# A change to a kernel

A Trainium2 kernel in Tile. Each change is traced through the code before it is run; then its result is given, and at the end why.

## The inputs

From the reference program:

~~~python
D_MODEL = 1024
BATCH = 1
SEQ = 256
DEPTH = 2
HEAD_DIM = 64
GRID_W = 64
Q_BLOCK = 128
EPS = 1e-6
NEG_BIG = -1e30
F_MIN = 1e-6
A_HEADS = 6
A_KV_HEADS = 2
ROPE_THETA = 10000.0
B_HEADS = 4
B_KEY_DIM = 64
B_CHUNK = 64
C_HEADS = 6
C_KV_HEADS = 2
C_BRANCHES = ((128, 1), (512, 4), (2048, 16))
D_FF = 2816
CONV_W = 3
A_W = A_HEADS * HEAD_DIM
B_W = B_HEADS * HEAD_DIM
B_K = B_HEADS * B_KEY_DIM
C_W = C_HEADS * HEAD_DIM
MIX_W = A_W + B_W + C_W
SPLITS = (A_W, A_KV_HEADS * HEAD_DIM, A_KV_HEADS * HEAD_DIM,
          B_K, B_K, B_K, B_W, B_W,
          C_W, C_KV_HEADS * HEAD_DIM, C_KV_HEADS * HEAD_DIM)
IN_W = sum(SPLITS)
CONV_CH = 512
CONV_K = 3
FOX_HEADS = 8
FOX_WIDTH = FOX_HEADS * HEAD_DIM
EVEN_IN = 3 * CONV_CH + 3 * FOX_WIDTH + FOX_HEADS
NSA_GROUPS = 4
NSA_HPG = 4
NSA_HEADS = NSA_GROUPS * NSA_HPG
NSA_WIDTH = NSA_HEADS * HEAD_DIM
NSA_KV = NSA_GROUPS * HEAD_DIM
CMP_LEN = 32
CMP_STRIDE = 16
SLC_LEN = 64
SLC_TOPN = 16
WINDOW = 512
SLC_QCHUNK = 16
def setup_inputs(seed=0):
    out = dict(first_inputs(seed))
    for name, value in second_inputs(seed + 1).items():
        if name != "x":
            out[name + "_2"] = value
    return out
def setup_inputs(seed=0):
    import zlib
    import numpy as np
    out = dict(_drawn_inputs(seed))
    spreads = {}
    factors = {'norm_g': 4.089,
     'a_q_norm': 8.0,
     'a_k_norm': 8.0,
     'b_out_norm': 8.0,
     'c_q_norm': 8.0,
     'c_k_norm': 8.0,
     'conv_b': 5.767,
     'ada_b_2': 5.015,
     'norm_g_2': 2.739,
     'even_q_g_2': 56.248,
     'even_k_g_2': 56.525,
     'odd_b_gate_2': 64.0,
     'odd_q_g_2': 47.817,
     'odd_k_g_2': 43.206,
     'odd_cmp_pos_2': 50.295,
     'rel_table_2': 26.28,
     'even_b_f_2': 30.912,
     'odd_cmp_w1_2': 3.312,
     'odd_cmp_w2_2': 2.738,
     'peer_w_q_2': 3.102,
     'peer_keys_2': 3.149,
     'peer_u_2': 3.807,
     'peer_v_2': 3.122}
    for name, (base, spread) in spreads.items():
        noise = np.random.default_rng([zlib.crc32(name.encode()), seed]).standard_normal(out[name].shape)
        drawn = base * np.exp(spread * noise) if base else spread * noise
        out[name] = jnp.asarray(drawn.astype(out[name].dtype))
    for name, factor in factors.items():
        out[name] = (out[name] * factor).astype(out[name].dtype)
    return out
~~~

## The kernel

This version passes the check below. Parts that the changes do not touch are left out, as marked.

~~~python
from contextlib import ExitStack
from itertools import chain
import math
import numpy as np
import concourse.bass as bass
import concourse.tile as tile
from concourse import mybir
from concourse.masks import make_identity
F32 = mybir.dt.float32
F32R = mybir.dt.float32r
BF16 = mybir.dt.bfloat16
I32 = mybir.dt.int32
# ... lines 13 to 15 left out
OP = mybir.AluOpType
AX = mybir.AxisListType
PSUM = bass.MemoryType.PSUM
S = 256
D = 1024
NCH = 8
EPS = 1e-6
NEG = -1e30
# ... lines 24 to 82 left out
def _even_w_in(w):
    parts = [w[:, 1536:2048], w[:, 2048:2560]]
    for j in range(4):
        for o in (512, 1024, 0):
            parts.append(w[:, o + j * 128 : o + j * 128 + 128])
# ... lines 88 to 93 left out
def _odd_w_in(w):
    parts = [w[:, 1024:1280], w[:, 1280:1536], w[:, 1536:1792], w[:, 2048:2304]]
    for h in _NSA_HEADS:
        parts.append(_hd(w, 0, h))
# ... lines 98 to 105 left out
def _vectors(i):
    cols = []
    at = [0]
    def put(name, a):
        a = np.ascontiguousarray(a, dtype=np.float32)
        assert a.shape[0] == 128
        VEC[name] = (at[0], a.shape[1])
        at[0] += a.shape[1]
        cols.append(a)
    for l in range(2):
        put(f"ada_b{l}", _cols(i["b_ada"][l]))
        put(f"ng{l}0", _cols(i["norm_g"][l, 0]))
        put(f"ng{l}1", _cols(i["norm_g"][l, 1]))
# ... lines 119 to 123 left out
        put(f"lb{l}", np.concatenate([i["b_lb"][0, l].reshape(4, 64), i["b_lb"][1, l].reshape(4, 64)], axis=1).T)
# ... lines 125 to 127 left out
    VEC["split"] = (at[0], 0)
    for l in range(2):
        put(f"ada_b{2 + l}", _cols(i["ada_b_2"][l]))
        put(f"ng{2 + l}0", _cols(i["norm_g_2"][l, 0]))
        put(f"ng{2 + l}1", _cols(i["norm_g_2"][l, 1]))
        if l == 0:
            VEC["split"] = (VEC["split"][0], at[0])
# ... lines 135 to 146 left out
def _constants():
    c = {}
    sel = np.zeros((128, 12, 32), np.float32)
    for ch in range(12):
        sel[:64, ch, 2 * ch] = 1
        sel[64:, ch, 2 * ch + 1] = 1
    c["c_sel"] = sel.reshape(128, 384)
    c["c_selT"] = np.ascontiguousarray(sel.transpose(2, 1, 0)).reshape(32, 1536)
# ... lines 155 to 167 left out
    c["c_rope"] = np.concatenate([np.concatenate([cos, cos]), np.concatenate([sin, sin])], axis=1)
# ... lines 169 to 175 left out
    c["c_dil"] = np.concatenate(strips, axis=1)
    a = np.arange(128)
    masks = [(a[:, None] == a[None, :])]
    for lv in range(7):
        m = 1 << lv
        same = (a[:, None] // (2 * m)) == (a[None, :] // (2 * m))
        masks.append(same & ((a[:, None] // m) != (a[None, :] // m)))
    c["c_lev"] = np.concatenate(masks, axis=1).astype(np.float32)
# ... lines 184 to 203 left out
    c["c_iota"] = np.broadcast_to(np.arange(128, dtype=np.float32)[None, :], (128, 128)).copy()
    return c
def _arrays(i):
# ... lines 207 to 210 left out
    for l in range(2):
        a[f"ada{l}"] = _ada(i["w_ada"][l])
        a[f"win{l}"], a[f"wv{l}"] = _first_w_in(i["w_in"][l])
# ... lines 214 to 217 left out
        a[f"ada{2 + l}"] = _ada(i["ada_w_2"][l])
# ... lines 219 to 236 left out
    a.update(_constants())
    return {k: np.ascontiguousarray(v) for k, v in a.items()}
class Prog:
    def __init__(self, tc, A, out, first=0, last=8):
        self.tc, self.nc, self.A, self.out = tc, tc.nc, A, out
        self.first, self.last = first, last
        self.wn = 0
        self.ada = []
        self.due, self.pace = 0.0, 0.0
# ... lines 246 to 252 stand in the diff
            kw["space"] = space
        if side is not None:
            kw["side"] = side
        return self.tc.tile_pool(name=name, bufs=bufs, reuse_waits="tile", **kw)
    def vec(self, name, k=None):
        o, n = VEC[name]
        o -= self.vec0
        return self.vecs[:, o : o + n] if k is None else self.vecs[:, o + k : o + k + 1]
    def background(self, pace=None):
        self.due += self.pace if pace is None else pace
        while self.due >= 1.0 and self.ada:
            self.due -= 1.0
            self.ada_step()
# ... lines 266 to 274 left out
    def step(self):
        g = self.side[0]
        try:
            next(g)
        except StopIteration:
            self.side.pop(0)
    def drain(self, pace=0.0):
        while self.side:
            n = len(self.side)
            self.step()
# ... lines 285 to 299 stand in the diff
            out=raw, in0=raw, in1=self.csil[1], scale=1.0, scalar=0.0,
            op0=OP.mult, op1=OP.add, accum_out=self.mods[l][:, o : o + 1])
    def need(self, l, k):
        while self.ada and self.ada[0] < (l, 8 * k + 8):
            self.ada_step()
    def split(self, raw, shape, tag="w"):
        nc = self.nc
        hi = self.slot(shape, F32R, "whi", 1)
        lo = self.slot(shape, F32R, "wlo", 1)
        nc.scalar.copy(hi, raw)
        self.behind(nc.vector.tensor_sub(lo, raw, hi), self.hold)
        return hi, lo
# ... lines 312 to 323 left out
    def load(self, src, shape):
        raw = self.slot(shape, F32, "raw", 0)
        self.nc.sync.dma_start(raw, src)
        return raw
    def psum(self, es, mm, mi, att):
# ... lines 329 to 333 left out
        if att:
            self.at = es.enter_context(self.pool(name=f"at{self.pn}", bufs=att, space=PSUM))
    def bank(self):
        return self.mm.tile([128, 512], F32, name="mm", tag="mm")
    def short(self):
        return [self.mi.tile([128, 512], F32, name="mi", tag="mi") for _ in range(2)]
    def bank2(self):
        return self.bank().rearrange("p (a b)->p a b", a=2)
    def behind(self, ins, prev):
        if prev is not None:
            self.tc.add_manual_dep(ins.ins, prev.ins.name,
                                   mybir.DependencyInfo(mybir.DependencyClass.NoSync, mybir.DependencyReason.DATA),
                                   reason="order")
    def mm3(self, ps, w, x, start, stop):
        nc = self.nc
        (wh, wl), (xh, xl) = w, x
        a = nc.tensor.matmul(ps, wh, xh, start=start, stop=False)
        nc.tensor.matmul(ps, wh, xl, start=False, stop=False)
        return a, nc.tensor.matmul(ps, wl, xh, start=False, stop=stop)
    def gemm(self, w, blocks, x, consume, kc=8, early=None):
        blocks = list(blocks)
        if early is not None and self.pre is not None:
            n = EARLY[self.st]
            self.gemm_early(w, blocks[:n], consume, early)
            blocks = blocks[n:]
        for b in blocks:
            p = self.bank()[:, 0:S]
            self.gemm_block(p, w, b, x, kc)
            consume(b, p)
    def gemm_block(self, p, w, b, x, kc, first=True, last=True):
        k = 0
        while k < kc:
            kn = min(8, kc - k)
            raw = self.load(w[b][:, k * 128 : (k + kn) * 128].rearrange("p (k n)->p k n", n=128), [128, kn, 128])
            wh, wl = self.split(raw, [128, kn, 128])
            for q in range(kn):
                self.mm3(p, (wh[:, q, :], wl[:, q, :]), (x[0][:, k + q, :], x[1][:, k + q, :]),
                         first and k + q == 0, last and k + q == kc - 1)
            k += kn
            self.between()
    def gemm_early(self, w, blocks, consume, more):
        nc = self.nc
        more = list(more)
        xa, y, chunk = self.pre
# ... lines 378 to 385 stand in the diff
                    p = more.pop(0) if more and n + m >= 4 - len(more) else self.bank()
# ... lines 387 to 393 stand in the diff
            t = self.sq.tile([128, S + 2], F32, name="ev", tag="ev", bufs=2)
            nc.vector.tensor_mul(t[:, 0:S], p[:, 0:S], y)
            nc.scalar.copy(t[:, S : S + 2], p[:, S : S + 2])
            nc.scalar.activation(t[:, 0:S], t[:, 0:S], AF.Identity, bias=t[:, S : S + 1])
            consume(b, t[:, 0:S])
            while done < NCH * (n + 1) // len(blocks):
# ... lines 400 to 405 stand in the diff
        for i in range(4):
            raw = self.load(w[i].rearrange("p (k n)->p k n", n=512), [128, 2, 512])
            wh, wl = self.split(raw, [128, 2, 512])
            for q in range(2):
                k = 2 * i + q
                for tb in range(2):
                    t = slice(tb * 128, tb * 128 + 128)
                    self.mm3r(ps[tb], (hi[:, k, t], lo[:, k, t]), (wh[:, q, :], wl[:, q, :]), k == 0, k == 7)
            self.between()
        for tb in range(2):
            nc.scalar.copy(V[:, tb, :], ps[tb])
    def mm3r(self, ps, w, x, start, stop):
        self.mm3(ps, w, x, start, stop)
    def rsqrt(self, pool, src, P, N, inv_n, tag):
# ... lines 420 to 422 left out
        nc.scalar.activation(y, src, AF.Abs_reciprocal_sqrt, bias=self.eps[:P, 0:1], scale=inv_n)
        nc.vector.tensor_scalar(out=v, in0=src, scalar1=inv_n, scalar2=EPS, op0=OP.mult, op1=OP.add)
        nc.vector.scalar_tensor_tensor(out=u, in0=y, scalar=-0.5, in1=y, op0=OP.mult, op1=OP.mult)
        nc.vector.tensor_mul(u, u, v)
        self.scaled = nc.vector.scalar_tensor_tensor(out=y, in0=u, scalar=1.5, in1=y, op0=OP.add, op1=OP.mult)
        return y
    def open_scratch(self):
        self.ns = ExitStack()
        self.nn = getattr(self, "nn", 0) + 1
        self.sq = self.ns.enter_context(self.pool(name=f"np{self.nn}", bufs=1, side="right"))
        self.pairs[1] = tuple(self.sq.tile([128, NCH, S + 2], F32R, name=f"pair1{c}") for c in "hl")
    def close_scratch(self):
        self.ns.close()
    def open_x(self, es, src):
        self.xn = getattr(self, "xn", 0) + 1
        self.xp = es.enter_context(self.pool(name=f"x{self.xn}", bufs=1, side="right"))
        self.X = self.xp.tile([128, NCH, S], F32, name="X")
        self.nc.scalar.dma_start(self.X, src.rearrange("p (c t)->p c t", c=NCH))
    def mod_part(self, l, k):
        nc = self.nc
        self.need(l, k)
        t = self.cp.tile([128, 8], F32, name=f"mp{l}{k}")
        nc.vector.tensor_add(t, self.mods[l][:, 8 * k : 8 * k + 8], self.vec(f"ada_b{l}")[:, 8 * k : 8 * k + 8])
        if k in (1, 4):
            nc.vector.scalar_tensor_tensor(out=t, in0=t, scalar=1.0, in1=self.vec(f"ng{l}{k // 4}"),
                                           op0=OP.add, op1=OP.mult)
        return t
    def pair(self, n):
        hi, lo = self.pairs[n]
        return hi[:, :, 0:S], lo[:, :, 0:S]
    def prepare(self, l, which):
# ... lines 454 to 456 left out
        hi, lo = self.pairs[which]
        bb = b.unsqueeze(2).to_broadcast([128, 8, 2])
        nc.scalar.copy(hi[:, :, S : S + 2], bb)
        nc.vector.tensor_sub(lo[:, :, S : S + 2], bb, hi[:, :, S : S + 2])
        ps = self.ssp.tile([128, 512], F32, name="ss", tag="ss")
        self.ahead = (a, b, ps[:, 0:S], (hi, lo))
    def square(self, c):
        nc = self.nc
        sq = self.sq.tile([128, S], F32, name="sq", tag="sq", bufs=2)
        nc.scalar.activation(sq, self.X[:, c, :], AF.Square)
        nc.tensor.matmul(self.ahead[2], self.ones, sq, start=(c == 0), stop=(c == NCH - 1))
# ... lines 468 to 473 stand in the diff
        if first:
            a = self.mod_part(l, 1 + 3 * which)
            b = self.mod_part(l, 0 + 3 * which)
            ps = self.ssp.tile([128, 512], F32, name="ss", tag="ss")
            self.ahead = (a, b, ps[:, 0:S], None)
            for c in range(NCH):
                self.square(c)
        a, b, ss, xa = self.ahead
        self.ahead = None
        y = self.rsqrt(self.sq, ss, 128, S, 1.0 / D, "rs")
        hi, lo = self.h = self.pair(1 - which)
        def chunk(c):
            t = self.sq.tile([128, S], F32, name="sq", tag="sq", bufs=2)
            nc.vector.scalar_tensor_tensor(out=t, in0=self.X[:, c, :], scalar=a[:, c : c + 1], in1=y,
                                           op0=OP.mult, op1=OP.mult)
            nc.scalar.activation(hi[:, c, :], t, AF.Identity, bias=b[:, c : c + 1])
            nc.vector.scalar_tensor_tensor(out=lo[:, c, :], in0=t, scalar=b[:, c : c + 1],
                                           in1=hi[:, c, :], op0=OP.add, op1=OP.subtract)
        if first:
            for c in range(NCH):
                chunk(c)
        self.pre = None if first else (xa, y, chunk)
    def residual(self, gate, nxt=None):
        nc = self.nc
        if nxt is not None:
            self.prepare(*nxt)
        def consume(b, p):
# ... lines 501 to 517 stand in the diff
    def head_bc(self, rstd, nh, c):
        ps = self.mi.tile([128, 512], F32, name="mi", tag="mi")
        self.nc.tensor.matmul(ps[:, 0:S], self.selT[:nh, c, :], rstd, start=True, stop=True)
        return ps[:, 0:S]
    def probs_T(self, pool, P0, P1, causal):
        nc = self.nc
        pt = self.mi.tile([128, 2, S], F32, name="mi", tag="mi")
        T = pool.tile([128, 2, S], F32, name="PT", tag="PT", bufs=2)
        nc.tensor.transpose(pt[:, 0, 0:128], P0[:, 0:128], self.ident)
        nc.tensor.transpose(pt[:, 0, 128:256], P1[:, 0:128], self.ident)
        if not causal:
            nc.tensor.transpose(pt[:, 1, 0:128], P0[:, 128:256], self.ident)
        nc.tensor.transpose(pt[:, 1, 128:256], P1[:, 128:256], self.ident)
        if causal:
            nc.scalar.copy(T.rearrange("p a b->p (a b)")[:, 0:256], pt.rearrange("p a b->p (a b)")[:, 0:256])
            nc.scalar.copy(T[:, 1, 128:256], pt[:, 1, 128:256])
        else:
            nc.scalar.copy(T, pt)
        return T
    def split_o(self, p, hi, lo, c):
        nc = self.nc
        nc.scalar.copy(hi[:, c, :], p)
# ... lines 540 to 557 stand in the diff
            g = big.tile([128, 2, S], F32, name="g")
            qg = big.tile([128, 8, S], F32, name="qg")
            V = big.tile([128, 2, 512], F32, name="V")
            ss = {}
            cg = big.tile([128, 1], F32, name="cg")
            nc.vector.tensor_scalar(out=cg, in0=self.vec(f"cqg{l}"), scalar1=0.125, scalar2=None, op0=OP.mult)
            def consume(b, p):
                if b < 4:
                    nc.scalar.activation(f[:, b, :], p, AF.Sigmoid)
                elif b < 6:
                    for e in range(2):
                        h = 2 * (b - 4) + e
                        src = p[64 * e : 64 * e + 64, :]
                        nc.scalar.copy(q[0:64, h, :], src)
                        nc.vector.tensor_copy(q[64:128, h, :], src)
                elif b < 8:
                    ss["silu"] = nc.scalar.activation(g[:, b - 6, :], p, AF.Silu)
                else:
                    c = b - 8
                    s = (self.vec(f"aqg{l}") if c < 3 else self.vec(f"akg{l}") if c == 3 else
                         cg if c < 7 else self.vec(f"ckg{l}"))
                    sq = wk.tile([128, S], F32, name="hsq", tag="hsq")
                    nc.scalar.activation(sq, p, AF.Square)
                    nc.scalar.activation(qg[:, c, :], p, AF.Copy, scale=s)
                    if c % 4 == 0:
                        ss[c // 4] = self.head_ss(8)
                    nc.tensor.matmul(ss[c // 4], self.sel[:, c % 4, :], sq, start=(c % 4 == 0), stop=(c % 4 == 3))
            oh, ol = self.pair(0)
            def attend(mixer):
                q0 = 4 * mixer
                vo = 384 * mixer
                rstd = self.rsqrt(wk, ss[mixer], 8, S, 1.0 / 64, "Kt")
                swap = list(range(16, 32)) + list(range(16))
                for n in (3, 0, 1, 2):
                    c = q0 + n
                    bc = self.head_bc(rstd, 8, n)
                    if mixer == 0:
                        sh = wk.tile([128, S], F32, name="rsh", tag="rsh")
                        nc.vector.stream_shuffle(sh, qg[:, c, :], swap)
                        nc.gpsimd.tensor_mul(sh, sh, rope[:, 1, :])
                        nc.vector.tensor_mul(qg[:, c, :], qg[:, c, :], rope[:, 0, :])
# ... lines 599 to 602 left out
                for c in range(3):
                    o = self.at.tile([128, S], F32, name="o", tag="o")
                    for hf in range(2):
# ... lines 606 to 610 left out
                        sp = self.at.tile([128, 2, S], F32, name="s", tag="s", bufs=2)
                        Pm = wk.tile([128, 2, S], F32, name="P", tag="P")
                        st = wk.tile([128, 8], F32, name="st", tag="st")
                        for qb in range(2):
                            nc.tensor.matmul(sp[:, qb, :], qT[:, qb * 128 : qb * 128 + 128], kT, start=True, stop=True)
                        if mixer == 0:
                            nc.vector.tensor_reduce(out=st[:, 0:2], in_=sp, op=OP.max, axis=AX.X)
                            nc.vector.tensor_scalar(out=st[:, 2:4], in0=st[:, 0:2], scalar1=-0.125, scalar2=None, op0=OP.mult)
                            for qb in range(2):
                                nc.scalar.activation(Pm[:, qb, :], sp[:, qb, :], AF.Exp, bias=st[:, 2 + qb : 3 + qb],
                                                     scale=0.125, accum_out=st[:, 4 + qb : 5 + qb])
                        else:
                            for qb in range(2):
                                nc.vector.tensor_tensor_reduce(
                                    out=Pm[:, qb, :], in0=sp[:, qb, :], in1=dil[:, h, 128 - 128 * qb : 384 - 128 * qb],
                                    scale=1.0, scalar=NEG, op0=OP.add, op1=OP.max, accum_out=st[:, qb : qb + 1])
                            nc.vector.tensor_scalar(out=st[:, 2:4], in0=st[:, 0:2], scalar1=-1.0, scalar2=None, op0=OP.mult)
                            for qb in range(2):
                                nc.scalar.activation(Pm[:, qb, :], Pm[:, qb, :], AF.Exp, bias=st[:, 2 + qb : 3 + qb],
                                                     accum_out=st[:, 4 + qb : 5 + qb])
                        nc.vector.reciprocal(st[:, 6:8], st[:, 4:6])
                        for qb in range(2):
                            nc.vector.tensor_scalar(out=Pm[:, qb, :], in0=Pm[:, qb, :], scalar1=st[:, 6 + qb : 7 + qb],
                                                    scalar2=None, op0=OP.mult)
                        T = self.probs_T(wk, Pm[:, 0, :], Pm[:, 1, :], False)
                        for kb in range(2):
# ... lines 637 to 644 stand in the diff
            self.beside([self.hgrn(l, big, wk, f, q, g, V, lev, oh, ol, ss["silu"])], SPINS[l])
            self.gemm(w, range(12, 16), self.h, consume)
            self.drain(DRAIN[l])
            gate = self.mod_part(l, 2)
# ... lines 649 to 656 stand in the diff
        nc.vector.tensor_scalar(out=f, in0=f, scalar1=1e-6, scalar2=None, op0=OP.max)
        lo_, up = slice(0, 64), slice(64, 128)
        pre = big.tile([128, 4, S], F32, name="pre")
        suf = big.tile([128, 4, S], F32, name="suf")
        tots = [big.tile([128, 1024], F32, name="tot0"), big.tile([128, 512], F32, name="tot1")]
        kg = wk.tile([128, 4, S], F32, name="Kt", tag="Kt")
        flat = lambda a: a.rearrange("p h t->p (h t)")
        self.behind(nc.scalar.activation(tots[0], flat(f), AF.Ln), after)
        nc.vector.tensor_scalar(out=f, in0=f, scalar1=-1.0, scalar2=1.0, op0=OP.mult, op1=OP.add)
# ... lines 666 to 668 left out
        nc.scalar.copy(flat(pre)[lo_], tots[0][lo_])
        nc.scalar.copy(flat(suf)[up], tots[0][up])
        at = big.tile([128, 2, 4, S], F32, name="attn")
        nc.gpsimd.memset(at, 0.0)
# ... lines 673 to 675 left out
        def score(Kt, Qt, lv):
            for sb in range(2):
# ... lines 678 to 681 left out
                nc.vector.copy_predicated(at[:, sb, :, t], lev[:, lv : lv + 1, :].to_broadcast([128, 4, 128]), ps)
        score(f, q, 0)
        for lv in range(8):
# ... lines 685 to 687 left out
            half = lambda a, e: flat(a).rearrange("p (b two m)->p b two m", two=2, m=m)[:, :, e, :]
            tot = tots[lv % 2][:, 0 : 2 * nb].rearrange("p (b two)->p b two", two=2)
# ... lines 690 to 700 left out
            if lv < 7:
                nc.vector.tensor_add(half(pre, 1), half(pre, 1), tot[:, :, 0:1].to_broadcast([128, nb, m]))
                nc.vector.tensor_add(half(suf, 0), half(suf, 0), tot[:, :, 1:2].to_broadcast([128, nb, m]))
                nc.vector.tensor_add(tots[(lv + 1) % 2][:, 0:nb].unsqueeze(2), tot[:, :, 0:1], tot[:, :, 1:2])
                score(Kt, Qt, lv + 1)
            else:
                for sb, r in ((0, lo_), (1, up)):
# ... lines 708 to 712 left out
                    nc.scalar.copy(at[:, sb, :, tt], ps)
        yield
        ss = self.head_ss(8)
        oc = wk.tile([128, 2, S], F32, name="oc", tag="oc", bufs=1)
        for c in range(2):
            o = self.mi.tile([128, 512], F32, name="mi", tag="mi")[:, 0:S]
            for e in range(2):
                h = 2 * c + e
                for sb in range(2):
                    nc.tensor.matmul(o[64 * e : 64 * e + 64, :], V[:, sb, 128 + 64 * h : 192 + 64 * h], at[:, sb, h, :],
                                     start=(sb == 0), stop=(sb == 1))
            sq = wk.tile([128, S], F32, name="hsq", tag="hsq")
            nc.scalar.activation(sq, o, AF.Square)
            nc.tensor.matmul(ss, self.sel[:, c, :], sq, start=(c == 0), stop=(c == 1))
            nc.vector.scalar_tensor_tensor(out=oc[:, c, :], in0=o, scalar=self.vec(f"bog{l}"), in1=g[:, c, :],
                                           op0=OP.mult, op1=OP.mult)
        rstd = self.rsqrt(wk, ss, 8, S, 1.0 / 64, "Kt")
        for c in range(2):
            bc = self.head_bc(rstd, 8, c)
            nc.vector.tensor_mul(oc[:, c, :], oc[:, c, :], bc)
            nc.scalar.copy(oh[:, 6 + c, :], oc[:, c, :])
            nc.vector.tensor_sub(ol[:, 6 + c, :], oc[:, c, :], oh[:, 6 + c, :])
    def ffn(self, l):
        tc, nc, A = self.tc, self.nc, self.A
        self.norm(l, 1)
        with ExitStack() as es:
# ... lines 739 to 743 left out
            cw = [self.vec(f"cw{l}{k}") for k in range(3)]
            cb = self.vec(f"cb{l}")
# ... lines 746 to 749 left out
            def consume(b, p):
# ... lines 751 to 753 left out
                nc.scalar.activation(y, p, AF.Identity, scale=cw[1][:, k : k + 1], bias=cb[:, k : k + 1])
                nc.vector.scalar_tensor_tensor(out=y[:, 1:S], in0=p[:, 0 : S - 1], scalar=cw[0][:, k : k + 1],
                                               in1=y[:, 1:S], op0=OP.mult, op1=OP.add)
                nc.vector.scalar_tensor_tensor(out=y[:, 0 : S - 1], in0=p[:, 1:S], scalar=cw[2][:, k : k + 1],
                                               in1=y[:, 0 : S - 1], op0=OP.mult, op1=OP.add)
                ys[e] = y
                if e == 1:
# ... lines 761 to 769 left out
                    nc.scalar.copy(h, y)
# ... lines 771 to 773 left out
            def down(j):
                raw = self.load(A[f"wdr{l}"][j].rearrange("p (k n)->p k n", n=128), [128, 8, 128])
                w = self.split(raw, [128, 8, 128])
                prev = None
                for k in range(8):
                    a, _ = self.mm3(accs[k], (w[0][:, k, :], w[1][:, k, :]), rows[j], j == 0 and k % 2 == 0, False)
                    if j == 0:
                        self.behind(a, prev)
                        prev = a
                self.between()
            self.gemm(A[f"wup{l}"], range(2 * NFF), self.h, consume, early=[acc[3].rearrange("p a b->p (a b)")])
            gate = self.mod_part(l, 5)
            add = self.residual(gate, (l + 1, 0) if l + 1 < self.last / 2 else None)
            for b in range(8):
                self.gemm_block(accs[b], A[f"wdn{l}"], b, (ah, al), NFF - NROW, first=False, last=b % 2 == 1)
                if b % 2 == 1:
                    add(b - 1, accs[b - 1])
                    add(b, accs[b])
    def even(self):
        tc, nc, A = self.tc, self.nc, self.A
        l = 2
        self.norm(l, 0)
        with ExitStack() as es:
            big = es.enter_context(self.pool(name="ev", bufs=1))
            wk = es.enter_context(self.pool(name="evw", bufs=2))
            self.selectors(big, 8, 16)
# ... lines 800 to 807 left out
            nc.vector.tensor_scalar(out=qs, in0=self.vec("eqg"), scalar1=0.125, scalar2=None, op0=OP.mult)
            ss = self.head_ss(16)
            cu = {}
            def consume(b, p):
                if b < 8:
                    sq = wk.tile([128, S], F32, name="hsq", tag="hsq")
                    nc.scalar.activation(sq, p, AF.Square)
# ... lines 815 to 837 left out
            def attend():
# ... lines 839 to 842 left out
                for c in range(4):
                    o = self.at.tile([128, S], F32, name="o", tag="o")
                    for hf in range(2):
# ... lines 846 to 852 left out
                        st = wk.tile([128, 8], F32, name="st", tag="st")
# ... lines 854 to 888 left out
        nc, A = self.nc, self.A
# ... lines 890 to 895 left out
        ps = self.bank2()
# ... lines 897 to 904 left out
        nc.scalar.activation(e, a, AF.Exp, scale=-1.0)
        one = big.tile([8, S], F32, name="one")
        nc.vector.memset(one, 1.0)
        nc.scalar.activation(u, e, AF.Ln, bias=one[:, 0:1])
# ... lines 909 to 923 left out
    def odd(self):
        tc, nc, A = self.tc, self.nc, self.A
        l = 3
        self.norm(l, 0)
        with ExitStack() as es:
# ... lines 929 to 970 left out
            def consume(b, p):
# ... lines 972 to 980 left out
                sq = wk.tile([128, S], F32, name="hsq", tag="hsq")
# ... lines 982 to 988 left out
            ss = self.head_ss(24)
# ... lines 990 to 1045 left out
            def scale():
# ... lines 1047 to 1058 left out
            def weigh(h):
# ... lines 1060 to 1067 left out
                st = wk.tile([128, 3, 8], F32, name="st", tag="st")
                views = []
                sp = [self.at.tile([128, 2, S], F32, name="s", tag="s") for _ in range(2)]
                for qb in range(2):
# ... lines 1072 to 1078 left out
                    bias = strip[:, h4, S - n :]
# ... lines 1080 to 1125 left out
            def first():
# ... lines 1127 to 1146 left out
    def peer(self, i):
        tc, nc, A = self.tc, self.nc, self.A
        l = 2 + i
        self.norm(l, 1)
        with ExitStack() as es:
            tail = es.enter_context(self.pool(name=f"pt{i}", bufs=1)).tile([128, NE - NH, S], F32, name="tail")
            q = tail[:, 0:8, :]
            def consume(b, p):
# ... lines 1155 to 1189 left out
            def scatter(t0, a, b, n, prev):
                ps = self.mi.tile([128, 4, 128], F32, name="mi", tag="mi")
                for t in range(4):
                    m = nc.tensor.matmul(ps[:, t, :], a[:, t, :], b[t], start=True, stop=True)
                    self.behind(m, prev)
# ... lines 1195 to 1197 left out
                for hv, j0, j1 in pieces(n, NE):
                    nc.scalar.copy(hv[:, :, t0 : t0 + 4].rearrange("p j t->p t j"), ps[:, :, j0:j1])
# ... lines 1200 to 1202 left out
            for j in range(NE):
                if j % 2 == 0:
                    ps = self.bank2()
                raw = self.load(A[f"pu{i}"][j].rearrange("p (k n)->p k n", n=128), [128, 8, 128])
                w = self.split(raw, [128, 8, 128])
                for k in range(8):
                    a, z = self.mm3(ps[:, j % 2, :], (w[0][:, k, :], w[1][:, k, :]),
                                    (self.h[0][:, k, :], self.h[1][:, k, :]), k == 0, k == 7)
                    if k == 0 and j % 2 == 1:
                        self.behind(a, end)
                end = z
                while tasks and spent < n_top * (j + 1) / J_TOP:
                    cost, task = tasks.pop(0)
# ... lines 1216 to 1225 left out
                while built:
                    scatter(T, *built.pop(0), j + 1 if j % 2 == 1 else j, end)
                    T += 4
                while T + 4 * len(built) < min(ready, S * (j + 1 - J_W0) / (NE - 2.0 - J_W0)):
                    built.append(onehots(T + 4 * len(built)))
            while T < S:
                scatter(T, *(built.pop(0) if built else onehots(T)), NE, None)
                T += 4
            es2.close()
            with ExitStack() as es3:
# ... lines 1236 to 1239 left out
                acc = [self.bank2() for _ in range(4)]
                for j in range(NE):
                    raw = self.load(A[f"pv{i}"][j].rearrange("p (k n)->p k n", n=128), [128, 8, 128])
                    w = self.split(raw, [128, 8, 128])
                    ph = wk.tile([128, S], F32R, name="ph", tag="ph")
                    pl = wk.tile([128, S], F32R, name="pl", tag="pl")
                    nc.scalar.copy(ph, chunk(j)[:, 0, :])
                    nc.vector.tensor_sub(pl, chunk(j)[:, 0, :], ph)
                    prev = None
                    for k in range(8):
                        a, _ = self.mm3(acc[k // 2][:, k % 2, :], (w[0][:, k, :], w[1][:, k, :]), (ph, pl),
                                        j == 0 and k % 2 == 0, j == NE - 1 and k % 2 == 1)
                        if j == 0:
                            self.behind(a, prev)
# ... lines 1254 to 1256 left out
                self.sq = wk
                add = self.residual(gate, (3, 0) if i == 0 and self.last > 6 else None)
                for k in range(8):
                    add(k, acc[k // 2][:, k % 2, :])
    def topk_tasks(self, i, big, wk, q, keys, ijg):
# ... lines 1262 to 1272 left out
        def heads(tb, h):
            def f():
# ... lines 1275 to 1285 left out
                nc.vector.tensor_scalar(out=c2[:, 0:16], in0=sv[:, 1, h, :], scalar1=sv[:, 0, h, 0:1], scalar2=None, op0=OP.add)
                nc.vector.tensor_tensor(out=c2[:, 16:72].rearrange("p (a b)->p a b", b=8),
                                        in0=sv[:, 0, h, 1:8].unsqueeze(2).to_broadcast([128, 7, 8]),
                                        in1=sv[:, 1, h, 0:8].unsqueeze(1).to_broadcast([128, 7, 8]), op=OP.add)
                nc.vector.tensor_scalar(out=c2[:, 72:80], in0=sv[:, 0, h, 8:16], scalar1=sv[:, 1, h, 0:1], scalar2=None, op0=OP.add)
# ... lines 1291 to 1296 left out
        def index(tb):
            nc.vector.tensor_scalar(out=ab[:, 0], in0=ci, scalar1=3, scalar2=None, op0=OP.logical_shift_right)
            nc.vector.tensor_scalar(out=ab[:, 1], in0=ci, scalar1=7, scalar2=None, op0=OP.bitwise_and)
            row, col, end = abf[:, 0], abf[:, 1], cif
            nc.vector.scalar_tensor_tensor(out=end, in0=ci, scalar=72, in1=ab[:, 1], op0=OP.is_ge, op1=OP.mult)
            nc.vector.tensor_scalar(out=row, in0=ab[:, 0], scalar1=-1.0, scalar2=0.0, op0=OP.add, op1=OP.max)
            nc.vector.tensor_add(row, row, end)
            nc.vector.tensor_scalar(out=col, in0=ab[:, 0], scalar1=1, scalar2=8.0, op0=OP.is_equal, op1=OP.mult)
            nc.vector.tensor_add(col, col, ab[:, 1])
            nc.vector.tensor_sub(col, col, end)
            nc.vector.tensor_copy(sif, si)
        def lookup(p, hh):
            io = self.iotab[:, 0:16]
            eq = wk.tile([128, 2, 16, 16], BF16, name="eq", tag="cand", bufs=1)
            for e in range(2):
                h = 2 * hh + e
                nc.vector.tensor_tensor(out=eq[:, e], in0=abf[:, p, h, :].unsqueeze(2).to_broadcast([128, 16, 16]),
                                        in1=io.unsqueeze(1).to_broadcast([128, 16, 16]), op=OP.is_equal)
                nc.vector.tensor_tensor(out=eq[:, e], in0=eq[:, e],
                                        in1=sif[:, p, h, :].unsqueeze(1).to_broadcast([128, 16, 16]), op=OP.mult)
            nc.vector.tensor_reduce(out=res[:, p, 32 * hh : 32 * hh + 32].rearrange("p (a b)->p a b", a=2),
                                    in_=eq, op=OP.add, axis=AX.X)
        def finish(tb):
            g = res[:, 2, :].rearrange("p (h k)->p h k", h=8)
            nc.vector.tensor_tensor(out=g, in0=cv, in1=cv[:, :, 0:1].to_broadcast([128, 8, 16]), op=OP.subtract)
            nc.scalar.activation(g, g, AF.Exp)
            nc.vector.tensor_reduce(out=sm[:, 0, :], in_=g, op=OP.add, axis=AX.X)
            nc.vector.reciprocal(sm[:, 1, :], sm[:, 0, :])
            nc.vector.tensor_tensor(out=g, in0=g, in1=sm[:, 1, :].unsqueeze(2).to_broadcast([128, 8, 16]), op=OP.mult)
# ... lines 1326 to 1328 left out
            for k in range(3):
                nc.scalar.activation(ijg[:, k, tb * 128 : tb * 128 + 128], ps[:, 128 * k : 128 * k + 128], AF.Copy,
                                     scale=-1.0 if k == 0 else 1.0)
        out = []
        for tb in range(2):
            out += [(3.2, heads(tb, h)) for h in range(8)]
            out.append((1.5, lambda tb=tb: index(tb)))
            out += [(2.0, lambda p=p, hh=hh: lookup(p, hh)) for p in range(2) for hh in range(4)]
            out.append((0.8, lambda tb=tb: finish(tb)))
        return out
    def load_vectors(self, pool, k):
        nc = self.nc
        s0, s1 = VEC["split"]
        self.vec0 = s0 if k else 0
        n = self.nv - s0 if k else s1
        self.vecs = pool.tile([128, n], F32, name=f"vecs{k}")
        nc.scalar.dma_start(self.vecs, self.A["vecs"][:, self.vec0 : self.vec0 + n])
    def lower_bounds(self, pool):
# ... lines 1347 to 1353 stand in the diff
        nc.scalar.activation(lbt[:, 2:4, :], lbt[:, 2:4, :], AF.Exp)
        nc.vector.tensor_add(lbt[:, 4, :], lbt[:, 2, :], lbt[:, 3, :])
# ... lines 1356 to 1362 stand in the diff
            self.cp = es.enter_context(self.pool(name="const", bufs=1))
            self.wp = es.enter_context(self.pool(name="wts", bufs=1))
            self.ssp = es.enter_context(self.pool(name="ss", bufs=1, space=PSUM))
            cp = self.cp
            self.nv = A["vecs"].shape[1]
            self.pairs = {0: tuple(cp.tile([128, NCH, S + 2], F32R, name=f"pair0{c}") for c in "hl")}
            self.ident = cp.tile([128, 128], F32, name="ident")
            self.ones = cp.tile([128, 128], F32, name="ones")
            self.eps = cp.tile([128, 1], F32, name="eps")
            self.iotab = cp.tile([128, 128], BF16, name="iotab")
            self.mods = {}
            self.csil = None, None
            self.park = [nc.dram_tensor(f"park{i}", (128, NCH * S), F32, kind="Internal").ap() for i in range(2)]
            self.scratch = nc.dram_tensor("scratch", (16, 384), F32, kind="Internal").ap()
# ... lines 1377 to 1386 stand in the diff
            self.ada = [(l, o) for l in layers for o in range(48)]
            self.xs, vs = ExitStack(), None
            for st in range(self.first, self.last):
                if vs is None or st == 4:
                    if vs is not None:
                        vs.close()
# ... lines 1393 to 1403 stand in the diff
                        self.psum(ws, *BANKS[st])
                    self.pace = PACE[st]
                    self.st = st
                    stages[st]()
                if st == 5 and self.last > 6:
                    self.open_scratch()
            nc.sync.dma_start(self.out.rearrange("p (c t)->p c t", c=NCH), self.X)
            if self.last not in (6, 8):
                self.close_scratch()
            self.xs.close()
            vs.close()
def kernel(**inputs):
# ... lines 1416 to 1419 left out
    A = {}
    feed = {}
    for name, a in arrays.items():
        n = f"in_{name}"
        A[name] = nc.dram_tensor(n, a.shape, mybir.dt.from_np(a.dtype), kind="ExternalInput").ap()
        feed[n] = a
    out = nc.dram_tensor("out_T", (128, NCH * S), F32, kind="ExternalOutput").ap()
# ... lines 1427 to 1431 left out
~~~

## The check

Each version is built for the chip and then run in the instruction-level simulator with its race detector on. The run must end, and the outputs must be finite and agree with the reference within bounds. A version can fail by a data race, a semaphore race, a deadlock, NaN or inf, wrong values, a read of memory that it has not written, or a refusal by the build. The simulator fills memory that was never written with NaN and refuses most reads of bytes that still belong to an earlier tile. Tile gives a tile its slot at its first write; tiles of one tag take their slots in the order in which the code first writes them, while other ready work may be reordered; a deadlock over slots is found when the kernel is built.

## Change 1, to the kernel above

~~~diff
--- before.py
+++ after.py
@@ -246,7 +246,8 @@
         self.side, self.turn, self.spin = [], 0.0, 0.0
         self.pre = None
         self.ahead = None
-        self.hold = self.scaled = None
+        self.hold = self.scaled = self.late = None
+        self.begun = []
     def pool(self, name, bufs, space=None, side=None):
         kw = {}
         if space is not None:
@@ -285,15 +286,15 @@
             self.background(pace)
             if len(self.side) == n:
                 self.side.append(self.side.pop(0))
-    def ada_step(self):
-        nc = self.nc
-        l, o = self.ada.pop(0)
+    def ada_step(self, at=0):
+        nc = self.nc
+        l, o = self.ada.pop(at)
         if self.csil[0] != (l // 2, self.xn):
             t = self.xp.tile([128, 1024], F32, name="csil", tag="csil", bufs=1)
             nc.sync.dma_start(t, self.A[f"c{l // 2 + 1}"].to_broadcast([128, 1024]))
             nc.scalar.activation(t, t, AF.Silu)
             self.csil = (l // 2, self.xn), t
-        if o == 0:
+        if l not in self.mods:
             self.mods[l] = self.cp.tile([128, 48], F32, name=f"mod{l}")
         raw = self.load(self.A[f"ada{l}"][o], [128, 1024])
         nc.vector.tensor_tensor_reduce(
@@ -378,8 +379,8 @@
         done = 0
         for n, b in enumerate(blocks):
             if n % 2 == 0:
-                two = []
-                for m, e in enumerate(blocks[n : n + 2]):
+                two = self.begun[n : n + 2]
+                for m, e in enumerate(blocks[n : n + 2] if not two else ()):
                     raw = self.load(w[e].rearrange("p (k n)->p k n", n=128), [128, 8, 128])
                     if n + m == 3:
                         self.hold = self.scaled
@@ -387,7 +388,7 @@
                     two.append((p, *self.split(raw, [128, 8, 128])))
                     self.between()
                 for ks in (range(7), range(7, 8)):
-                    for p, wh, wl in two:
+                    for p, wh, wl in two if n >= len(self.begun) else ():
                         for k in ks:
                             self.mm3(p[:, 0 : S + 2], (wh[:, k, :], wl[:, k, :]), (xa[0][:, k, :], xa[1][:, k, :]), k == 0, k == 7)
             p = two[n % 2][0]
@@ -400,6 +401,7 @@
                 chunk(done)
                 done += 1
         self.hold = None
+        self.begun = []
     def gemm_v(self, w, hi, lo, V):
         nc = self.nc
         ps = [self.bank() for _ in range(2)]
@@ -468,6 +470,32 @@
         if c == 3:
             one = self.sq.tile([128, 1], F32, name="one", tag="one")
             nc.scalar.activation(one, sq[:, 0:1], AF.Abs_reciprocal_sqrt, bias=self.eps)
+    def begin(self, l, w, blocks, banks):
+        nc = self.nc
+        mod = self.cp.tile([128, 2, NCH], F32, name="mod0")
+        b, a = mod[:, 0, :], mod[:, 1, :]
+        hi, lo = self.pairs[0]
+        ps = self.ssp.tile([128, 512], F32, name="ss", tag="ss")
+        self.ahead = (a, b, ps[:, 0:S], (hi, lo))
+        self.begun = []
+        for e, p in zip(blocks, banks):
+            raw = self.load(w[e].rearrange("p (k n)->p k n", n=128), [128, 8, 128])
+            self.begun.append((p, *self.split(raw, [128, 8, 128])))
+        bias = self.vec(f"ada_b{l}")
+        for c in range(NCH):
+            for o in (8 + c, c):
+                self.ada_step(self.ada.index((l, o)))
+            m = self.mods[l]
+            nc.vector.tensor_add(mod[:, :, c : c + 1], m[:, 0 : 16].rearrange("p (a k)->p a k", a=2)[:, :, c : c + 1],
+                                 bias[:, 0:16].rearrange("p (a k)->p a k", a=2)[:, :, c : c + 1])
+            nc.vector.scalar_tensor_tensor(out=a[:, c : c + 1], in0=a[:, c : c + 1], scalar=1.0,
+                                           in1=self.vec(f"ng{l}0", c), op0=OP.add, op1=OP.mult)
+            bb = b[:, c : c + 1].to_broadcast([128, 2])
+            nc.scalar.copy(hi[:, c, S : S + 2], bb)
+            nc.vector.tensor_sub(lo[:, c, S : S + 2], bb, hi[:, c, S : S + 2])
+            self.scaled_chunk(c)
+            for p, wh, wl in self.begun:
+                self.mm3(p[:, 0 : S + 2], (wh[:, c, :], wl[:, c, :]), (hi[:, c, :], lo[:, c, :]), c == 0, c == 7)
     def norm(self, l, which):
         nc = self.nc
         first = self.ahead is None
@@ -501,17 +529,22 @@
             x = self.X[:, b, :]
             nc.vector.scalar_tensor_tensor(out=x, in0=p, scalar=gate[:, b : b + 1], in1=x, op0=OP.mult, op1=OP.add)
             if nxt is not None:
-                a, _, _, (hi, lo) = self.ahead
-                nc.scalar.activation(hi[:, b, 0:S], x, AF.Copy, scale=a[:, b : b + 1])
-                nc.vector.scalar_tensor_tensor(out=lo[:, b, 0:S], in0=x, scalar=a[:, b : b + 1], in1=hi[:, b, 0:S],
-                                               op0=OP.mult, op1=OP.subtract)
-                self.square(b)
+                self.scaled_chunk(b)
         return consume
+    def scaled_chunk(self, c):
+        nc = self.nc
+        x = self.X[:, c, :]
+        a, _, _, (hi, lo) = self.ahead
+        self.late = nc.scalar.activation(hi[:, c, 0:S], x, AF.Copy, scale=a[:, c : c + 1])
+        nc.vector.scalar_tensor_tensor(out=lo[:, c, 0:S], in0=x, scalar=a[:, c : c + 1], in1=hi[:, c, 0:S],
+                                       op0=OP.mult, op1=OP.subtract)
+        self.square(c)
     def selectors(self, pool, n, nh):
         self.sel = pool.tile([128, n, nh], F32, name="sel")
         self.selT = pool.tile([nh, n, 128], F32, name="selT")
-        self.nc.scalar.dma_start(self.sel, self.A["c_sel"].rearrange("p (a b)->p a b", b=32)[:, 0:n, 0:nh])
+        first = self.nc.scalar.dma_start(self.sel, self.A["c_sel"].rearrange("p (a b)->p a b", b=32)[:, 0:n, 0:nh])
         self.nc.scalar.dma_start(self.selT, self.A["c_selT"].rearrange("p (a b)->p a b", b=128)[0:nh, 0:n, :])
+        return first
     def head_ss(self, nh):
         ps = self.ssp.tile([128, 512], F32, name="ss", tag="ss")
         return ps[:nh, 0:S]
@@ -540,18 +573,23 @@
         nc.vector.tensor_sub(lo[:, c, :], p, hi[:, c, :])
     def mixers(self, l):
         tc, nc, A = self.tc, self.nc, self.A
+        w = A[f"win{l}"]
+        early = self.short()
+        if self.ahead is None:
+            self.begin(l, w, range(4), [self.bank(), self.bank(), *early])
         self.norm(l, 0)
         with ExitStack() as es:
             big = es.enter_context(self.pool(name=f"mix{l}", bufs=1))
             wk = es.enter_context(self.pool(name=f"mwk{l}", bufs=2))
-            self.selectors(big, 4, 8)
+            late = self.late
+            self.behind(self.selectors(big, 4, 8), late)
             rope = big.tile([128, 2, S], F32, name="rope")
             dil = big.tile([128, 6, 384], F32, name="dil")
             lev = big.tile([128, 8, 128], U8, name="lev")
-            nc.scalar.dma_start(rope, A["c_rope"].rearrange("p (a b)->p a b", a=2))
-            nc.scalar.dma_start(dil, A["c_dil"].rearrange("p (a b)->p a b", a=6))
+            self.behind(nc.scalar.dma_start(rope, A["c_rope"].rearrange("p (a b)->p a b", a=2)), late)
+            self.behind(nc.scalar.dma_start(dil, A["c_dil"].rearrange("p (a b)->p a b", a=6)), late)
             levf = wk.tile([128, 8, 128], F32, name="Kt", tag="Kt")
-            nc.scalar.dma_start(levf, A["c_lev"].rearrange("p (a b)->p a b", a=8))
+            self.behind(nc.scalar.dma_start(levf, A["c_lev"].rearrange("p (a b)->p a b", a=8)), late)
             nc.gpsimd.tensor_copy(lev, levf)
             f = big.tile([128, 4, S], F32, name="f")
             q = big.tile([128, 4, S], F32, name="q")
@@ -637,8 +675,7 @@
                             nc.tensor.matmul(o[off : off + 64, :], V[:, kb, vo + off : vo + off + 64], T[:, kb, :],
                                              start=(kb == 0), stop=(kb == 1))
                     self.split_o(o, oh, ol, 3 * mixer + c)
-            w = A[f"win{l}"]
-            self.gemm(w, [0, 1, 2, 3, 6, 7, 8, 9, 10, 11], self.h, consume, early=self.short())
+            self.gemm(w, [0, 1, 2, 3, 6, 7, 8, 9, 10, 11], self.h, consume, early=early)
             self.gemm_v(A[f"wv{l}"], *self.h, V)
             self.beside([chain(attend(0), attend(1))], SPINS[l])
             self.gemm(w, [4, 5], self.h, consume)
@@ -649,8 +686,8 @@
             self.gemm(A[f"wout{l}"], range(8), (oh, ol), self.residual(gate, (l, 1) if self.last > 2 * l + 1 else None))
     def hgrn(self, l, big, wk, f, q, g, V, lev, oh, ol, after):
         nc = self.nc
-        lb, oml = self.lower[l]
         if l > 0:
+            lb, oml = self.lower_bounds(big)
             for h in range(4):
                 nc.vector.tensor_scalar(out=f[:, h, :], in0=f[:, h, :], scalar1=oml[:, h : h + 1],
                                         scalar2=lb[:, h : h + 1], op0=OP.mult, op1=OP.add)
@@ -1347,7 +1384,6 @@
         nc = self.nc
         lbt = pool.tile([128, 6, 4], F32, name="lbt")
         b0, b1 = self.vec("lb0"), self.vec("lb1")
-        nc.vector.memset(lbt[:, 0, :], 0.0)
         nc.vector.tensor_tensor(out=lbt[:, 1, :], in0=b0, in1=b1, op=OP.max)
         nc.vector.tensor_sub(lbt[:, 2, :], b0, lbt[:, 1, :])
         nc.vector.tensor_sub(lbt[:, 3, :], b1, lbt[:, 1, :])
@@ -1356,7 +1392,7 @@
         nc.vector.reciprocal(lbt[:, 4, :], lbt[:, 4, :])
         nc.vector.tensor_mul(lbt[:, 5, :], lbt[:, 3, :], lbt[:, 4, :])
         nc.vector.tensor_scalar(out=lbt[:, 4, :], in0=lbt[:, 5, :], scalar1=-1.0, scalar2=1.0, op0=OP.mult, op1=OP.add)
-        self.lower = [(lbt[:, 0, :], None), (lbt[:, 5, :], lbt[:, 4, :])]
+        return lbt[:, 5, :], lbt[:, 4, :]
     def build(self):
         tc, nc, A = self.tc, self.nc, self.A
         with ExitStack() as es:
@@ -1377,10 +1413,6 @@
             make_identity(nc, self.ident)
             nc.gpsimd.memset(self.ones, 1.0)
             nc.gpsimd.memset(self.eps, EPS)
-            with self.pool(name="io", bufs=1) as io:
-                t = io.tile([128, 128], F32, name="iota")
-                nc.scalar.dma_start(t, A["c_iota"])
-                nc.vector.tensor_copy(self.iotab, t)
             stages = [lambda: self.mixers(0), lambda: self.ffn(0), lambda: self.mixers(1), lambda: self.ffn(1),
                       self.even, lambda: self.peer(0), self.odd, lambda: self.peer(1)]
             layers = range(self.first // 2, (self.last + 1) // 2)
@@ -1393,11 +1425,13 @@
                     vs = ExitStack()
                     vp = vs.enter_context(self.pool(name=f"vec{st // 4}", bufs=1))
                     self.load_vectors(vp, st // 4)
-                    if st < 4:
-                        self.lower_bounds(vp)
                 if st == self.first:
                     self.open_x(self.xs, A["xT"])
                     self.open_scratch()
+                    iota = self.sq.tile([128, 128], F32, name="iota")
+                    nc.gpsimd.iota(iota, pattern=[[1, 128]], base=0, channel_multiplier=0,
+                                   allow_small_or_imprecise_dtypes=True)
+                    nc.gpsimd.tensor_copy(self.iotab, iota)
                 with ExitStack() as ws:
                     self.weights(ws, WMORE[st])
                     if st != 6:
~~~

### Trace

1. The hunks, in order.
- `__init__`: adds `self.late`, `self.begun`.
- `ada_step`: pops at index `at`; `mods[l]` is created at first use instead of at `o == 0`.
- `gemm_early`: takes `two` from `self.begun`, skips loads and matmuls for begun blocks, clears `begun`.
- New `begin`: tile `mod0` in `cp`, `pairs[0]`, bank `ss`, four splits (tags `raw`, `whi`, `wlo`), ada steps, matmuls into two `mm` and two `mi` banks.
- `scaled_chunk`: code moved out of `residual`; records `self.late`.
- `selectors` returns its first DMA.
- `mixers`: `short()` moved up, `begin` called, four ScalarE DMAs ordered behind `late`.
- `hgrn` and `lower_bounds`: `lbt` is built in `big` for `l > 0`; the memset of row 0 goes.
- `build`: pool `io` removed; GpSimd iota into `self.sq`, copied to `iotab`.

2. Which pair does `begin` use? `prepare` takes `self.pairs[which]` and `norm` writes `self.pair(1 - which)`. For `norm(0, 0)` the scaled input is `pairs[0]` and `self.h` is `pairs[1]`. `begin` writes `hi, lo = self.pairs[0]`, and `first` is now false, so `self.pre = (xa, y, chunk)` with `xa` the full `[128, 8, 258]` pair. `open_scratch` created `pairs[1]` just before. The later `oh, ol = self.pair(0)` overwrites the same tiles after the matmuls that read them, and Tile tracks that dependency.

3. Is every byte of `mod0` written before it is read? The view `m[:, 0:16]` with `a=2` gives row 0 = columns 0..7 and row 1 = columns 8..15. `mod_part` uses k=0 (columns 0..7) for `b` and k=1 (8..15) for `a`; `b, a = mod[:, 0, :], mod[:, 1, :]` agrees. Trip c=0: ada steps (0,8) and (0,0) write `mods[0]` columns 8 and 0, and the add reads exactly those. Trip c=3: columns 11 and 3. Trip c=7: columns 15 and 7. The first step has o=8, so `if l not in self.mods` creates the tile there. `self.vec("ng00", c)` is column c, matching `(t + 1) * ng`.

4. Can `self.ada.index((l, o))` raise? `begin` runs only when `self.ahead is None`, which is stage 0; later stages get `ahead` from `prepare`. `begin` calls no `between()`, so the list still holds all 16 entries. Afterwards its head is (0,16), and `need(0, 2)` pops up to (0,23).

5. Matmul operands. Columns 256..257 of chunk c are written by `nc.scalar.copy(hi[:, c, S : S + 2], bb)` and the following `tensor_sub`; columns 0..255 by `scaled_chunk(c)`. All 258 columns exist before `mm3` reads `hi[:, c, :]`. The output is 258 fp32 = 1032 bytes, inside one 2 KiB bank. Four groups are open at once, each in its own `[128, 512]` tile, plus `ss`. The Trainium skill, PSUM — Partial Sum Buffer, says a start clears the written-bits only of the bank holding the output, so `c == 0` on one block leaves the others intact.

6. PSUM slots. Two `mm`, two `mi` and one `ss` tile are live. `gemm_v` already holds two `mm` banks and `short()` two `mi` tiles. The line `n + m >= 4 - len(more)` shows `mixers(1)` using the same two-plus-two arrangement, so no new bank count arises. Moving `short()` above `norm` changes no first write, and `norm` writes no `mi` tile.

7. `gemm_early` indices. n=0: `two = begun[0:2]`, no loads, `0 >= 4` is false, so no matmuls; `p = two[0][0]`. n=2: `begun[2:4]`, the two `mi` banks. Blocks 0..3 are the first four of `[0, 1, 2, 3, 6, ...]`, matching `range(4)`. The table `EARLY` is left out. With `EARLY[0] = 4`, `done` runs 2, 4, 6, 8 and all chunks of `self.h` are written. If it is larger, n=4 finds `begun[4:6]` empty and loads normally. With an empty `begun`, `n >= 0` restores the old path.

8. Weight slots: how many `whi` and `wlo` tiles are live? Each begun pair is read on every trip up to c=7, so four `whi` and four `wlo` tiles of 8×128×4 = 4096 bytes per partition are live together. In the passing code `two` holds two pairs at most. Could this close a cycle? Split 3's `nc.scalar.copy(hi, raw)` needs a third slot. With only two slots, it waits for block 0's release, which follows its c=7 matmul. That matmul has no data dependency on split 3, but on TensorE the c=0 matmuls of block 2 are written before it. Tile may reorder ready work, so blocks 0 and 1 could finish first. The ada loads are the tighter point: tag `raw` is first written in code order, four weight loads and then 16 ada loads. The raw tile of block 2 is released only after its split. With R raw slots and H split slots below 4, blocks H..3 keep 4−H raw slots; the ada loads proceed only if R > 4−H. With H=2 and R=2 they block, chunk 0 never forms, and the cycle closes. With H≥4, or R≥3 at H=2, it stays open. `slot`, `weights` and `WMORE` are left out, so neither H nor R can be read off; the printed lines do not establish the cycle.

9. Manual edges. `self.late` at stage 0 is the ScalarE activation of chunk 7 in `begin`. The four DMAs are also issued on ScalarE, so the NoSync edge orders one queue. Does `late` depend on any of them? It reads `X` and `mod0`, which depend on the `open_x` and `load_vectors` DMAs, written earlier and not behind `late`. No cycle forms. For l=1 `late` is the last `scaled_chunk` of the previous ffn's `add`. Pool `big` opens after `begin`, and data readers of `rope`, `dil`, `sel` still wait on the DMAs through Tile.

10. `lower_bounds`. Row 0 of `lbt` was read only as `lower[0]`, never used since `if l > 0` guards the use. Rows 1..5 are written before they are read in the printed lines; row 4 is read by the reciprocal after the `tensor_add`. `vecs0` is live through stage 3, and `hgrn(1)` runs in stage 2. Growth in `big` is 96 bytes.

11. Iota. The Trainium skill, GPSIMD Engine Reference, lists iota as a GpSimd operation; both tiles are SBUF. Pattern `[[1, 128]]` with multiplier 0 gives 0..127 on every partition, equal to `c_iota` and exact in bf16. The skill warns that consecutive Pool instructions do not order cores, but the copy reads the partitions its own core wrote. `self.sq` grows by 512 bytes and `cp` trades `mp00`, `mp01` for `mod0`. The removed block takes along its own DMA-to-copy wait.

12. Weighing. Values, first writes and PSUM groups close on printed lines. No fault is certain. The riskiest new access is the four-pair hold in `self.begun` ahead of the ada loads on tag `raw`; a slot deadlock is possible there, depending on counts that are left out. The riskiest closed access is the matmul read of `hi[:, c, :]`, closed by `self.scaled_chunk(c)` and the two-column writes before it. The forecast is a pass, with deadlock as the next most likely outcome.

Verdict before the run: it passes the check (chance of passing: 62 in 100).

### Result

The version deadlocked.

~~~text
DeadlockException: Deadlock detected!
Tile mod0_110 (needed by I-146, InstTensorTensor from kernel.py::489) is waiting for a slot of tag 'mod0' (without tag= or offset=, a tile's tag is its name) of pool 'const' (bufs=1); all of that tag's slots are held by mod0_139.
Tile whi_444 (needed by I-446, InstTensorCopy from kernel.py::310) is waiting for a slot of tag 'whi' (without tag= or offset=, a tile's tag is its name) of pool 'wts' (bufs=3); all of that tag's slots are held by whi_114, whi_120, whi_126.
Tile raw_580 (needed by I-581, InstDMACopy from kernel.py::327) is waiting for a slot of tag 'raw' (without tag= or offset=, a tile's tag is its name) of pool 'wts' (bufs=4); all of that tag's slots are held by raw_442, raw_474, raw_506, raw_542.
Tile csil_7038 (needed by I-7039, InstDMACopy from kernel.py::294) is waiting for a slot of tag 'csil' (without tag= or offset=, a tile's tag is its name) of pool 'x1' (bufs=1); all of that tag's slots are held by csil_136.
Tile whi_544 (needed by I-546, InstTensorCopy from kernel.py::310) is waiting for a slot of tag 'whi' (without tag= or offset=, a tile's tag is its name) of pool 'wts1' (bufs=1); all of that tag's slots are held by whi_132.
Tile raw_767 (needed by I-768, InstDMACopy from kernel.py::327) is waiting for a slot of tag 'raw' (without tag= or offset=, a tile's tag is its name) of pool 'wts1' (bufs=1); all of that tag's slots are held by raw_672.
If the tiles on a line above must be live at the same time, raise bufs= for their tag or give some of them another tag.
  line 1461, in kernel: with tile.TileContext(nc) as tc:
~~~

## Trying a fix

The message's first line says that mod0_110, needed by an InstTensorTensor, waits in pool const (bufs=1) for the slot held by mod0_139. Two different tiles carry that name: begin creates `mod = self.cp.tile([128, 2, NCH], F32, name="mod0")`, and ada_step creates `name=f"mod{l}"`, which is mod0 for l = 0. Without `tag=` or `offset=` the name is the tag. The step for (0, 8) writes mods[0] first and takes the slot. The `nc.vector.tensor_add(mod[:, :, c : c + 1], ...)` of trip 0 then needs the slot while it reads mods[0], whose later columns are still to be written and read. Neither can proceed. The added tile's name set this off. Both tiles must be live together, so the begin tile needs a tag of its own; no printed cp tile uses norm0.

~~~diff
--- before.py
+++ after.py
@@ -473,5 +473,5 @@
     def begin(self, l, w, blocks, banks):
         nc = self.nc
-        mod = self.cp.tile([128, 2, NCH], F32, name="mod0")
+        mod = self.cp.tile([128, 2, NCH], F32, name="norm0")
         b, a = mod[:, 0, :], mod[:, 1, :]
         hi, lo = self.pairs[0]
~~~

With separate tags the add of trip 0 gets its slot, and chunk 0 can form. The message shows three whi slots in wts and one in wts1, enough for the four begun pairs; whi_444 then waits only for their matmuls. The ada loads need no split slot. The new tag adds 64 bytes of data per partition, before padding, while mp00 and mp01 are gone. A space refusal or a second fault in the new early path remains possible, but a pass is likely. Chance of passing: 88 in 100.

The patched version passed the check.

The run confirms that the slot clash was the fault the check met, and that the four-pair hold builds; the patched version was not run on a chip. The patch cures the fault for the check and gives up no overlap and no part of the change, only a small slot in `const`. Renaming the `f"mod{l}"` tile would serve too. "enough for the four begun pairs" rested on `whi` alone: the message prints no `wlo` count, and `slot` and `weights` are left out. The pass shows only that the slots sufficed.

## Why change 1 failed

Without `tag=` or `offset=` a tile's name is its tag, and Tile gives the slot at the first write, as the message and the check's text state. A first write that reads the tile holding its only slot waits on every schedule. Before the change the `f"mod{l}"` line stood alone: the sums went to tiles named `f"mp{l}{k}"`, each its own tag.

On a chip. The build stops while the instructions are being ordered, so no program exists and nothing reaches a chip.

The trace in hindsight. Step 3 asked "Is every byte of `mod0` written before it is read?" and noted that `if l not in self.mods` "creates the tile there", without expanding `name=f"mod{l}"` at l=0. Both `tile` calls and `name="const", bufs=1` are printed, and one `tensor_add` reads one tile while writing the other. Step 1 listed "tile `mod0` in `cp`", and no step compared tags.

Step 11's "`cp` trades `mp00`, `mp01` for `mod0`" counts a new slot where none arises. Step 12's "No fault is certain" is false. So is its claim that first writes "close on printed lines": the new tile, not the four-pair hold, was the riskiest new access.

Step 8 suspected a deadlock on `whi` and `raw`. The message shows 3+1 = 4 `whi` slots and 4+1 = 5 `raw` slots across `wts` and `wts1`, which meets the step's own condition for staying open. The patched version keeps the four-pair hold unchanged and passes, so that was not the cause.

To carry over. When a change adds a tile to a pool, expand every formatted tile name of that pool that serves as a tag (`f"mod{l}"` at l=0) and compare it with the new tile's tag, or with its name if it has no tag. No more tiles of one tag can be live together than `bufs` gives slots; with `bufs=1`, no two can.
